# A change to a kernel

A Trainium2 kernel in Tile. Each change is traced through the code before it is run; then its result is given, and at the end why.

## The inputs

From the reference program:

~~~python
D_MODEL = 1024
BATCH = 1
SEQ = 256
DEPTH = 1
MEM_LEN = 256
EPS = 1e-6
S5_WIDTH = 512
S5_GROUP = 16
S5_GROUPS = S5_WIDTH // S5_GROUP
S5_STATE = 64
SGU_WIDTH = 1024
SGU_HEADS = 8
SGU_HEAD_DIM = SGU_WIDTH // SGU_HEADS
CHUNK = 128
XATTN_HEADS = 4
XATTN_HEAD_DIM = D_MODEL // XATTN_HEADS
D_FF = ((8 * D_MODEL // 3 + 255) // 256) * 256
OFF_U = S5_WIDTH
OFF_V = OFF_U + SGU_WIDTH
OFF_GA = OFF_V + SGU_WIDTH
OFF_GB = OFF_GA + D_MODEL
IN_COLS = OFF_GB + D_MODEL
DEPTH_2 = 2
HEAD_DIM = 64
NA_HEADS = 8
NA_WIDTH = NA_HEADS * HEAD_DIM
GRID_W = 64
NA_KH_MAX = 8
NA_KW = 16
NA_QCOLS = 16
NA_KCOLS = NA_QCOLS + NA_KW
SW_HEADS = 8
SW_KV_HEADS = 2
SW_GROUP = SW_HEADS // SW_KV_HEADS
SW_WIDTH = SW_HEADS * HEAD_DIM
SW_KV_WIDTH = SW_KV_HEADS * HEAD_DIM
SW_WINDOW = 128
SW_BLOCK = 128
ROT_DIM = HEAD_DIM // 4
ROPE_THETA = 500000.0
OFF_QNA = NA_WIDTH
OFF_KNA = 2 * NA_WIDTH
OFF_VNA = 3 * NA_WIDTH
OFF_QSW = OFF_VNA + SW_WIDTH
OFF_KSW = OFF_QSW + SW_KV_WIDTH
def setup_inputs(seed=0):
    out = dict(first_inputs(seed))
    for name, value in second_inputs(seed + 1).items():
        if name != "x":
            out[name + "_2"] = value
    return out
def setup_inputs(seed=0):
    import zlib
    import numpy as np
    out = dict(_drawn_inputs(seed))
    spreads = {}
    factors = {'mix_norm_g': 4.813,
     's5_lam_re': 64.0,
     's5_lam_im': 25.248,
     's5_log_step': 28.939,
     's5_b_re': 40.496,
     's5_b_im': 40.928,
     's5_c_re': 40.96,
     's5_c_im': 40.208,
     'sgu_ln_g': 8.0,
     'sgu_ln_b': 8.0,
     'sgu_bias': 7.67,
     'xattn_norm_g': 8.0,
     'mem_norm_g': 8.0,
     'ffn_norm_g': 4.039,
     'final_norm_g': 2.759,
     'emb_ln_g_2': 2.87,
     'emb_ln_b_2': 2.811,
     'b_gate_2': 8.0,
     'na_rpb_2': 8.0,
     'sw_sink_2': 8.0,
     'w_branch_na_2': 3.361,
     'w_branch_sw_2': 4.879,
     'w_out_2': 2.759}
    for name, (base, spread) in spreads.items():
        noise = np.random.default_rng([zlib.crc32(name.encode()), seed]).standard_normal(out[name].shape)
        drawn = base * np.exp(spread * noise) if base else spread * noise
        out[name] = __import__('jax').numpy.asarray(drawn.astype(out[name].dtype))
    for name, factor in factors.items():
        out[name] = (out[name] * factor).astype(out[name].dtype)
    return out
~~~

## The kernel

This version passes the check below. Parts that the changes do not touch are left out, as marked.

~~~python
import math
from contextlib import ExitStack
import numpy as np
import concourse.bass as bass
import concourse.tile as tile
from concourse import mybir
from concourse._compat import with_exitstack
from concourse.bass import ds
F32 = mybir.dt.float32
F32R = mybir.dt.float32r
BF = mybir.dt.bfloat16
I32 = mybir.dt.int32
AF = mybir.ActivationFunctionType
OP = mybir.AluOpType
AX = mybir.AxisListType
PSUM = bass.MemoryType.PSUM
DRAM = bass.MemoryType.DRAM
T = 256
NEG = -1e30
ALPHA = 4.0 ** 0.25
NFB = 7
VEC = ["mix_norm_g", "xattn_norm_g", "mem_norm_g", "ffn_norm_g", "final_norm_g",
# ... lines 23 to 25 left out
VCOL = {n: 8 * i for i, n in enumerate(VEC)}
@with_exitstack
def tile_net(ctx: ExitStack, tc: tile.TileContext, A):
    nc = tc.nc
    V, S, G, TE = nc.vector, nc.scalar, nc.gpsimd, nc.tensor
    tt, stt, tsc = V.tensor_tensor, V.scalar_tensor_tensor, V.tensor_scalar
    act = S.activation
    const = ctx.enter_context(tc.tile_pool(name="const", bufs=1))
    rawp = ctx.enter_context(tc.tile_pool(name="raw", bufs=4))
    wp = ctx.enter_context(tc.tile_pool(name="wp", bufs=4))
    big = ctx.enter_context(tc.tile_pool(name="big", bufs=9))
    sm = ctx.enter_context(tc.tile_pool(name="sm", bufs=2))
    ps_mm = ctx.enter_context(tc.tile_pool(name="ps_mm", bufs=4, space=PSUM))
    ps_sc = ctx.enter_context(tc.tile_pool(name="ps_sc", bufs=2, space=PSUM))
    ps_tr = ctx.enter_context(tc.tile_pool(name="ps_tr", bufs=2, space=PSUM))
    dram = ctx.enter_context(tc.tile_pool(name="dram", bufs=1, space=DRAM))
    def bigt(name, shape=(128, 8, 256), dt=F32):
        return big.tile(list(shape), dt, tag="big", name=name)
    vec = const.tile([128, 8 * len(VEC)], F32, name="vec")
    G.dma_start(vec, A["vec"])
    def col(name, k):
        return vec[:, VCOL[name] + k:VCOL[name] + k + 1]
    jp = const.tile([128, 128], I32, name="jp")
    G.iota(jp, pattern=[[1, 128]], base=0, channel_multiplier=-1)
    ident = const.tile([128, 128], F32, name="ident")
    tsc(ident, jp, 0.0, None, op0=OP.is_equal)
    ones = const.tile([128, 128], F32, name="ones")
    V.memset(ones, 1.0)
    nmean = const.tile([128, 128], F32, name="nmean")
    V.memset(nmean, -1.0 / 1024.0)
    def split(h, l, src, scale=None):
        if scale is None:
            act(h, src, AF.Copy)
            tt(l, src, h.bitcast(F32), op=OP.subtract)
        else:
            act(h, src, AF.Copy, scale=scale)
            stt(l, src, scale, h.bitcast(F32), op0=OP.mult, op1=OP.subtract)
    def load_w(ap, kt, cw, pool_cols=0, raw=None):
        n = kt * cw // 2
        if raw is None:
            raw = rawp.tile([128, 2048], F32, tag="raw", name="raw")
            nc.sync.dma_start(raw[:, :2 * n], ap)
        out = []
        for i in range(2):
            h = wp.tile([128, 1024], F32R, tag="wh", name="wh")
            l = wp.tile([128, 1024], F32R, tag="wl", name="wl")
            r = raw[:, i * n:(i + 1) * n]
            act(h[:, :n], r, AF.Copy)
            m = n - pool_cols
            tt(l[:, :m], r[:, :m], h[:, :m].bitcast(F32), op=OP.subtract)
            if pool_cols:
                G.tensor_tensor(out=l[:, m:n], in0=r[:, m:], in1=h[:, m:n].bitcast(F32), op=OP.subtract)
            out.append(tuple(t[:, :n].rearrange("p (k c) -> p k c", c=cw) for t in (h, l)))
        return out
    def cm_unit(w, x, kt, k0=0, out=None, start=True, stop=True):
        xh, xl = x
        no = w[0][0].shape[2] // 128
        if out is None:
            out = [ps_mm.tile([128, 2, 256], F32, tag="mm", name="mm") for _ in range((no + 1) // 2)]
        for k in range(kt):
            wh, wl = w[2 * k // kt]
            kk = k % (kt // 2)
            for o in range(no):
                dst = out[o // 2][:, o % 2, :]
                for i, (a, b) in enumerate(((wh, xh), (wh, xl), (wl, xh))):
                    TE.matmul(dst, a[:, kk, o * 128:(o + 1) * 128], b[:, k0 + k, :],
                              start=start and k == 0 and i == 0 and o % 2 == 0,
                              stop=stop and k == kt - 1 and i == 2, skip_group_check=True)
        return out
    def tm_unit(w, x, kt):
        xh, xl = x
        out = ps_mm.tile([128, 2, 256], F32, tag="mm", name="mm")
        for k in range(kt):
            wh, wl = w[2 * k // kt]
            kk = k % (kt // 2)
            for t in range(2):
                s = slice(t * 128, (t + 1) * 128)
                for i, (a, b) in enumerate(((xh, wh), (xl, wh), (xh, wl))):
                    TE.matmul(out[:, t, :], a[:, k, s], b[:, kk, :],
                              start=k == 0 and i == 0 and t == 0,
                              stop=k == kt - 1 and i == 2, skip_group_check=True)
        return out
    def rsqrt(v, n):
        h = sm.tile([128, 16], F32, tag="rq", name="rq", bufs=6)[:, :n]
        y = sm.tile([128, 16], F32, tag="rq", name="rq", bufs=6)[:, :n]
        a = sm.tile([128, 16], F32, tag="rq", name="rq", bufs=6)[:, :n]
        tsc(a.bitcast(I32), v.bitcast(I32), 1, None, op0=OP.logical_shift_right)
        tsc(y.bitcast(I32), a.bitcast(I32), -1, 0x5F3759DF, op0=OP.mult, op1=OP.add)
        tsc(h, v, -0.5, None, op0=OP.mult)
        for _ in range(3):
            tt(a, y, y, op=OP.mult)
            tt(a, a, h, op=OP.mult)
            stt(y, a, 1.5, y, op0=OP.add, op1=OP.mult)
        return y
    def tok_sums(acc):
        p = ps_tr.tile([128, 512], F32, tag="tr", name="tsum")
        for t in range(2):
            TE.matmul(p[:, t:t + 1], acc[:, t * 128:(t + 1) * 128], ones[:, 0:1], start=t == 0,
                      stop=True, skip_group_check=True)
        return p
    def bcast_tok(r):
        d = sm.tile([128, 2, 128], F32, tag="diag", name="diag", bufs=1)
        p = ps_tr.tile([128, 512], F32, tag="tr", name="bc")
        for t in range(2):
            tsc(d[:, t], ident, r[:, t:t + 1], None, op0=OP.mult)
            TE.matmul(p[:, t * 128:(t + 1) * 128], ones, d[:, t], start=t == 0, stop=True,
                      skip_group_check=True)
        return p[:, :256]
    def rs_of(acc, eps):
        p = tok_sums(acc)
        v = sm.tile([128, 2], F32, tag="var", name="var")
        tsc(v, p[:, 0:2], 1.0 / 1024.0, eps, op0=OP.mult, op1=OP.add)
        return rsqrt(v, 2)
    def over2(ap):
        return ap[:, None, :].to_broadcast([128, 2, 256])
    def square_acc(acc, chunk, c, eng=V):
        sq = sm.tile([128, 2, 256], F32, tag="t2", name="sq", bufs=6)
        act(sq, chunk, AF.Square)
        if c == 0:
            eng.tensor_tensor(out=acc, in0=sq[:, 0], in1=sq[:, 1], op=OP.add)
        else:
            for j in range(2):
                eng.tensor_tensor(out=acc, in0=acc, in1=sq[:, j], op=OP.add)
    def acc_tile():
        return sm.tile([128, 256], F32, tag="acc", name="acc", bufs=3)
    def rms_full(src, gname):
# ... lines 152 to 156 left out
        for c in range(4):
            n = sm.tile([128, 2, 256], F32, tag="t2", name="nrm", bufs=6)
# ... lines 159 to 163 left out
    class Residual:
        def __init__(self, h, gname):
            self.h, self.g = h, gname
            self.acc = acc_tile()
            self.xh, self.xl = bigt("xh", dt=F32R), bigt("xl", dt=F32R)
        def unit(self, c, p):
            ch = self.h[:, 2 * c:2 * c + 2]
            tt(ch, ch, p, op=OP.add)
            for k in (2 * c, 2 * c + 1):
                split(self.xh[:, k], self.xl[:, k], self.h[:, k], col(self.g, k))
            square_acc(self.acc, ch, c, G)
        def finish(self):
            self.rs = rs_of(self.acc, 1e-6)
            pb = bcast_tok(self.rs)
            self.rsB = sm.tile([128, 256], F32, tag="rsB", name="rsB", bufs=1)
            act(self.rsB, pb, AF.Copy)
    class Norm:
        def __init__(self, z, g, b):
            self.z, self.g, self.b = z, g, b
            self.acc = acc_tile()
            self.eh, self.el = bigt("eh", (128, 8, 258), F32R), bigt("el", (128, 8, 258), F32R)
            for i, n in enumerate((g, b)):
                v = vec[:, VCOL[n]:VCOL[n] + 8]
                act(self.eh[:, :, 256 + i], v, AF.Copy)
                tt(self.el[:, :, 256 + i], v, self.eh[:, :, 256 + i].bitcast(F32), op=OP.subtract)
        def unit(self, c):
            z = self.z
            for k in (2 * c, 2 * c + 1):
                split(self.eh[:, k, :256], self.el[:, k, :256], z[:, k], col(self.g, k))
            if c == 0:
                tt(self.acc, z[:, 0], z[:, 1], op=OP.add)
            else:
                for k in (2 * c, 2 * c + 1):
                    tt(self.acc, self.acc, z[:, k], op=OP.add)
        def center(self, pre=None):
            z, self.pre = self.z, pre
            pm = ps_tr.tile([128, 512], F32, tag="tr", name="mean")[:, :256]
            TE.matmul(pm, nmean, self.acc, start=True, stop=True)
            self.nmu = const2.tile([128, 256], F32, tag="nmu", name="nmu", bufs=1)
            act(self.nmu, pm, AF.Copy)
            acc2 = acc_tile()
            for c in range(4):
                ch = z[:, 2 * c:2 * c + 2]
                tt(ch, ch, over2(pm), op=OP.add)
                square_acc(acc2, ch, c, G)
            self.sums = tok_sums(acc2)
        def finish(self, eps=1e-5):
            z, p, pre = self.z, self.sums, self.pre
            v = sm.tile([128, 2], F32, tag="var", name="var")
# ... lines 213 to 215 left out
            else:
                r2 = sm.tile([128, 2], F32, tag="r2", name="r2")
# ... lines 218 to 223 left out
            self.rsB = sm.tile([128, 256], F32, tag="rsB", name="rsB", bufs=1)
# ... lines 225 to 233 left out
        def early(self, w, dst):
            out = [ps_mm.tile([128, 512], F32, tag="mm", name="mm") for _ in range(2)]
            for k in range(8):
                wh, wl = w[k // 4]
                for o in range(2):
                    for i, (a, b) in enumerate(((wh, self.eh), (wh, self.el), (wl, self.eh))):
                        TE.matmul(out[o][:, :258], a[:, k % 4, o * 128:(o + 1) * 128], b[:, k, :],
                                  start=k == 0 and i == 0, stop=k == 7 and i == 2)
            c = const2.tile([128, 2, 2], F32, tag="wgb", name="wgb", bufs=8)
# ... lines 243 to 246 left out
        def settle(self, dst, c):
            for o in range(2):
                stt(dst[:, o], self.nmu, c[:, o, 0:1], dst[:, o], op0=OP.mult, op1=OP.add)
            tt(dst, dst, over2(self.rsB), op=OP.mult)
    def transpose4(srcs):
        p = ps_tr.tile([128, 4, 128], F32, tag="tr", name="tp")
        for i, s in enumerate(srcs):
            TE.transpose(p[:, i, :], s, ident)
        return p
# ... lines 256 to 262 left out
    for c in range(2):
        p = cm_unit(load_w(w_in[c], 8, 256), n, 8)[0]
        s5.take(c, p)
    s5.load_u()
# ... lines 267 to 269 left out
    zs = sm.tile([128, 2, 4], F32, tag="zs", name="zs", bufs=1)
    for c in range(4):
        p = tm_unit(load_w(w_in[6 + c], 8, 256), n, 8)
        for t in range(2):
            act(zv[:, t, c * 256:(c + 1) * 256], p[:, t], AF.Gelu_apprx_tanh,
# ... lines 275 to 280 left out
    bias_b, gB, bB = sg[:, 1], sb[:, 0], sb[:, 1]
    for dst, nm in ((gB, "sgu_ln_g"), (bB, "sgu_ln_b"), (bias_b, "sgu_bias")):
        G.dma_start(dst, bass.AP(tensor=A[nm].tensor, offset=A[nm].offset, ap=[[0, 128], [1, 1024]]))
    mu = sm.tile([128, 2], F32, tag="mu", name="mu")
    V.tensor_reduce(out=mu, in_=zs, op=OP.add, axis=AX.X)
    tsc(mu, mu, 1.0 / 1024.0, None, op0=OP.mult)
    ss = sm.tile([128, 2], F32, tag="var", name="ss")
    ss2 = sm.tile([128, 2, 2], F32, tag="var4", name="ss2")
    for t in range(2):
        tsc(zv[:, t], zv[:, t], mu[:, t:t + 1], None, op0=OP.subtract)
        for q in range(2):
            junk = sm.tile([128, 512], F32, tag="t2", name="junk", bufs=6)
# ... lines 293 to 300 left out
    for c in range(4):
        p = cm_unit(load_w(w_in[2 + c], 8, 256), n, 8)[0]
        act(zu[:, 2 * c:2 * c + 2], p, AF.Gelu_apprx_tanh)
        step()
    def gate(i, nm):
        dst = bigt(nm)
        for c in range(4):
            p = cm_unit(load_w(w_in[10 + 4 * i + c], 8, 256), n, 8)[0]
            act(dst[:, 2 * c:2 * c + 2], p, AF.Tanh, scale=0.5)
            step()
        return dst
    yh, yl = bigt("yh", dt=F32R), bigt("yl", dt=F32R)
    for t in range(2):
        for q in range(2):
            p = ps_sc.tile([128, 4, 128], F32, tag="sc", name="sgu")
# ... lines 316 to 319 left out
            y = sm.tile([128, 4, 128], F32, tag="t2", name="sguy", bufs=6)
# ... lines 321 to 326 left out
    for c in range(4):
        p = cm_unit(load_w(A["w_proj_b"][c], 8, 256), (yh, yl), 8)[0]
        stt(mrg[:, 2 * c:2 * c + 2], gb[:, 2 * c:2 * c + 2], 1.0, p, op0=OP.add, op1=OP.mult)
        step()
# ... lines 331 to 335 left out
    for c in range(4):
        p = cm_unit(load_w(A["w_k"][c], 8, 256), mn, 8)[0]
        act(kT[:, 2 * c:2 * c + 2], p, AF.Copy)
        step()
    for c in range(4):
        p = tm_unit(load_w(A["w_v"][c], 8, 256), mn, 8)
        act(vm[:, :, c * 256:(c + 1) * 256], p, AF.Copy)
        step()
# ... lines 344 to 348 left out
    split(gh, gl, gy)
    ps = cm_unit(load_w(A["s5_w_glu"][0], 4, 512), (gh, gl), 4)
    ahl = bigt("ahl", dt=F32R)
    ah, al = ahl[:, 0:4], ahl[:, 4:8]
    for i in range(2):
        a = sm.tile([128, 2, 256], F32, tag="t2", name="glu", bufs=6)
# ... lines 355 to 364 left out
    for u in range(2):
        ps = cm_unit(load_w(A["w_proj_a"][u], 4, 512), (ah, al), 4)
        for i in range(2):
            c = 2 * u + i
            y = sm.tile([128, 2, 256], F32, tag="t2", name="pa", bufs=6)
# ... lines 370 to 373 left out
    for c in range(4):
        p = cm_unit(load_w(A["w_out"][c], 8, 256), (mh, ml), 8)[0]
        res.unit(c, p)
    res.finish()
    qT = bigt("qT")
    for c in range(4):
        p = cm_unit(load_w(A["w_q"][c], 8, 256), (res.xh, res.xl), 8)[0]
        tt(qT[:, 2 * c:2 * c + 2], p, over2(res.rsB), op=OP.mult)
    pT = bigt("pT", (128, 4, 2, 256))
    for t in range(2):
        for q in range(2):
            p = ps_sc.tile([128, 2, 256], F32, tag="sc", name="xs")
# ... lines 386 to 390 left out
            mx = sm.tile([128, 2], F32, tag="mx", name="mx")
            den = sm.tile([128, 2], F32, tag="den", name="den")
            V.tensor_reduce(out=mx, in_=p, op=OP.max, axis=AX.X)
            tsc(mx, mx, -1.0 / 16.0, None, op0=OP.mult)
            e = sm.tile([128, 2, 256], F32, tag="t2", name="xe", bufs=6)
# ... lines 396 to 405 left out
    for hd in range(4):
        p = ps_sc.tile([128, 2, 256], F32, tag="sc", name="xo")
# ... lines 408 to 413 left out
    for c in range(4):
        p = cm_unit(load_w(A["w_xo"][c], 8, 256), (oh, ol), 8)[0]
        res.unit(c, p)
    res.finish()
    const2 = ctx.enter_context(tc.tile_pool(name="const2", bufs=1))
    cosT = const2.tile([128, 256], F32, name="cosT")
    sinT = const2.tile([128, 256], F32, name="sinT")
    perm = const2.tile([128, 128], F32, name="perm")
    swm = const2.tile([128, 2, 256], F32, name="swm")
    nam = const2.tile([128, 64], F32, name="nam")
    sink = const2.tile([128, 2, 8], F32, name="sink")
    for dst, nm in ((cosT, "c_cos"), (sinT, "c_sin"), (perm, "c_perm"), (swm, "c_swm"), (nam, "c_nam")):
        G.dma_start(dst, A[nm])
    G.dma_start(sink, bass.AP(tensor=A["sink"].tensor, offset=A["sink"].offset, ap=[[0, 128], [1, 16]]))
    hb = const2.tile([128, 2, 16], F32, name="hb")
    tsc(hb.rearrange("p a b -> p (a b)"), vec[:, VCOL["b_gate_2.0a"]:VCOL["b_gate_2.0a"] + 32], 0.5, None,
        op0=OP.mult)
    def dense_ffn(wg, wu, wd1, wd2, x, rsB, finish, nrm=None):
        hh, hl = [], []
        early = {}
        if nrm is not None:
            for c in range(3):
                if c % 2 == 0:
                    raw = bigt("raw", (128, 4, 2, 256))
                for i, w in enumerate((wg, wu)):
                    d = raw[:, 2 * (c % 2) + i]
                    early[c, i] = d, nrm.early(load_w(w[c], 8, 256), d)
                if c == 0:
                    x = nrm.finish()
        for c in range(11):
# ... lines 444 to 447 left out
            g = sm.tile([128, 2, 256], F32, tag="t2", name="fg", bufs=6)
            u = sm.tile([128, 2, 256], F32, tag="t2", name="fu", bufs=6)
            if (c, 0) in early:
# ... lines 451 to 457 left out
                continue
            pg = cm_unit(load_w(wg[c], 8, 256), x, 8)[0]
            pu = cm_unit(load_w(wu[c], 8, 256), x, 8)[0]
            if rsB is not None:
                tt(g, pg, over2(rsB), op=OP.mult)
# ... lines 463 to 469 left out
        for c in range(4):
            ps = cm_unit(load_w(wd1[c, 0], 8, 256), (hh[0], hl[0]), 8, stop=False)
            cm_unit(load_w(wd1[c, 1], 8, 256), (hh[1], hl[1]), 8, out=ps, start=False, stop=False)
            cm_unit(load_w(wd2[c], 6, 256), (hh[2], hl[2]), 6, out=ps, start=False)
            finish(c, ps[0])
    acc_sq = acc_tile()
    norms = []
    def ffn1_fin(c, p):
        if c == 0:
            norms.append(Norm(h, "emb_ln_g_2", "emb_ln_b_2"))
        ch = h[:, 2 * c:2 * c + 2]
        tt(ch, ch, p, op=OP.add)
        square_acc(acc_sq, ch, c, G)
        for k in (2 * c, 2 * c + 1):
            act(h[:, k], h[:, k], AF.Copy, scale=col("final_norm_g", k))
        norms[0].unit(c)
    dense_ffn(A["w_gate"], A["w_up"], A["w_down1"], A["w_down2"], (res.xh, res.xl), res.rsB, ffn1_fin)
    nabp = ctx.enter_context(tc.tile_pool(name="nabp", bufs=2))
    def attention(qT, kT, ktile, v_of, bias, sink_of, yh, yl):
        po = [ps_sc.tile([128, 8, 64], F32, tag="sc", name="po") for _ in range(2)]
        den = sm.tile([128, 2, 8], F32, tag="aden", name="aden")
        def values(i, s, e):
            o = 2 * i + s
            tp = transpose4([e[:, t, m * 128:(m + 1) * 128] for t in range(2) for m in range(2)])
            pT = sm.tile([128, 4, 128], F32, tag="t2", name="pT", bufs=6)
            act(pT, tp, AF.Copy)
            for t in range(2):
                for m in range(2):
                    TE.matmul(po[t][:, o], pT[:, 2 * t + m], v_of(m, i, s), start=m == 0, stop=m == 1)
        last = None
        for i in range(4):
            for s in range(2):
                r, o = slice(s * 64, (s + 1) * 64), 2 * i + s
                p = ps_mm.tile([128, 2, 256], F32, tag="mm", name="as")
# ... lines 504 to 506 left out
                e = sm.tile([128, 2, 256], F32, tag="t2", name="ae", bufs=6)
                stt(e, p, 0.125, bias(i, s), op0=OP.mult, op1=OP.add)
                mx = sm.tile([128, 2], F32, tag="mx", name="mx")
# ... lines 510 to 512 left out
                else:
                    sk = sink_of(i, s)
                    tsc(mx, mx, sk, -1.0, op0=OP.max, op1=OP.mult)
                    es = sm.tile([128, 2], F32, tag="es", name="es")
# ... lines 517 to 527 left out
        for t in range(2):
            tk = slice(t * 128, (t + 1) * 128)
            o = sm.tile([128, 8, 64], F32, tag="t2", name="ao", bufs=6)
# ... lines 531 to 535 left out
    def nab(l):
        out = [nabp.tile([128, 4, 2, 256], F32, tag="nab", name="nab") for _ in range(2)]
        for i, bt in enumerate(out):
            G.dma_start(bt, A["rpb"][l, i])
            bf = bt.rearrange("p h t (r c) -> p (h t r) c", c=64)
            G.tensor_tensor(out=bf, in0=bf, in1=nam[:, None, :].to_broadcast([128, 32, 64]), op=OP.add)
        return out
    def mixer(l, x, nrm, bias, done):
# ... lines 544 to 547 left out
        kv, qr = (sm.tile([128, 2, 256], F32, tag="t2", name=n, bufs=6) for n in ("kv", "qr"))
        early = []
        for c, d in zip((0, 1, 2, 3, 8, 6), [qk[:, 2 * c:2 * c + 2] for c in range(4)] + [kv, qr]):
            early.append((d, nrm.early(load_w(w[c], 8, 256), d)))
            if c == 1:
                xs = nrm.finish()
# ... lines 554 to 558 left out
        for c in range(2):
            p = tm_unit(load_w(w[4 + c], 8, 256), xs, 8)
            act(vn[:, :, c * 256:(c + 1) * 256], p, AF.Copy)
        nhl = bigt("nhl", dt=F32R)
# ... lines 563 to 565 left out
        def rope(dst, src, n):
            p = ps_tr.tile([128, 2, 256], F32, tag="tr", name="rp")
            for j in range(n):
                TE.matmul(p[:, j], perm, src[:, j], start=j == 0, stop=True, skip_group_check=True)
            a = sm.tile([128, 2, 256], F32, tag="t2", name="ra", bufs=6)
            b = lambda t: t[:, None, :].to_broadcast([128, n, 256])
            tt(a[:, :n], p[:, :n], b(sinT), op=OP.mult)
            G.tensor_tensor(out=dst, in0=src, in1=b(cosT), op=OP.mult)
            tt(dst, dst, a[:, :n], op=OP.add)
# ... lines 575 to 580 left out
        next(att)
        p = cm_unit(load_w(w[7], 8, 256), xs, 8)[0]
        qr = sm.tile([128, 2, 256], F32, tag="t2", name="qr", bufs=6)
        act(qr, p, AF.Copy)
# ... lines 585 to 589 left out
        def both():
            yield from att
            yield from attention(qs, ks, lambda i: 0, lambda m, i, s: vs[:, m, s * 64:(s + 1) * 64],
                                 lambda i, s: swm, lambda i, s: sink[:, l, i + 4 * s:i + 4 * s + 1], sh, sl)
        steps = both()
        gt = [bigt("gt") for _ in range(2)]
        for i in range(2):
            for c in range(4):
                p = cm_unit(load_w(w[9 + 4 * i + c], 8, 256), xs, 8)[0]
                for j in range(2):
                    k = 2 * c + j
# ... lines 601 to 608 left out
        for u in range(2):
            ps = cm_unit(load_w(A["w_branch_na_2"][l, u], 4, 512), (nh, nl), 4)
            for i in range(2):
                c = 2 * u + i
                stt(mrg[:, 2 * c:2 * c + 2], gt[0][:, 2 * c:2 * c + 2], 1.0, ps[i], op0=OP.add, op1=OP.mult)
        for u in range(2):
            ps = cm_unit(load_w(A["w_branch_sw_2"][l, u], 4, 512), (sh, sl), 4)
            for i in range(2):
                c = 2 * u + i
                y = sm.tile([128, 2, 256], F32, tag="t2", name="my", bufs=6)
# ... lines 619 to 621 left out
        for c in range(4):
            p = cm_unit(load_w(A["w_out_2"][l, c], 8, 256), (mh, ml), 8)[0]
            ch = x[:, 2 * c:2 * c + 2]
            stt(ch, ch, ALPHA, p, op0=OP.mult, op1=OP.add)
# ... lines 626 to 630 left out
    def ln1_unit(c):
        if c == 0:
            ln.append(Norm(x, "ln1_g_2.0", "ln1_b_2.0"))
        ln[0].unit(c)
# ... lines 635 to 637 left out
    def ffn2_fin(c, p):
        if c == 0:
            ln.append(Norm(x, "ln2_g_2.0", "ln2_b_2.0"))
        ch = x[:, 2 * c:2 * c + 2]
        stt(ch, ch, ALPHA, p, op0=OP.mult, op1=OP.add)
        ln[1].unit(c)
    dense_ffn(A["ffn_w_gate_2"], A["ffn_w_up_2"], A["ffn_w_down1_2"], A["ffn_w_down2_2"], None, None, ffn2_fin, ln[0])
    ln[1].center()
    moe = Moe(tc, A, x, dict(bigt=bigt, sm=sm, load_w=load_w, split=split, ones=ones, ps_mm=ps_mm, ps_sc=ps_sc,
                             ps_tr=ps_tr, transpose4=transpose4, jp=jp, rawp=rawp, nabp=nabp, rsqrt=rsqrt, vec=vec),
              ctx)
    mixer(1, x, ln[1], bias, moe.unit)
    moe.run()
class S5:
    NG = 4
    def __init__(self, tc, A, dram, env):
        self.tc, self.nc, self.A = tc, tc.nc, A
        self.__dict__.update(env)
        self.st = ExitStack()
        self.p = self.st.enter_context(tc.tile_pool(name="s5", bufs=1))
        self.ud = dram.tile([4, 128, 256], F32, name="s5u")
        self.kd = dram.tile([32, 16, 240], F32, name="s5k")
        self.yd = dram.tile([32, 16, 8, 32], F32, name="s5y")
        self.u = self.p.tile([128, 4, 8, 32], F32, tag="s5A", name="s5_u")
    def close(self):
        self.st.close()
    def take(self, c, p):
        nc = self.nc
        for q in range(2):
            nc.scalar.activation(self.u[:, 2 * c + q], p[:, q].rearrange("p (k j) -> p j k", j=8), AF.Copy)
        nc.gpsimd.dma_start(self.ud[2 * c:2 * c + 2].rearrange("q p x -> p q x"),
                            self.u[:, 2 * c:2 * c + 2].rearrange("p q j k -> p q (j k)"))
    def exp(self, dst, x):
        V = self.nc.vector
# ... lines 672 to 687 left out
    def sincos(self, s, c, w):
        V = self.nc.vector
# ... lines 690 to 730 left out
    def t64(self, dt=F32):
        return self.p.tile([128, 64], dt, tag="s5t", name="s5t", bufs=11)
    def cmul(self, ore, oim, are, aim, bre, bim, shape):
        V = self.nc.vector
        n = int(np.prod(shape[1:]))
        t = [self.p.tile([128, 512], F32, tag="s5_tmp", name="s5cm", bufs=2) for _ in range(2)]
        f = lambda x: x[:shape[0], :n].rearrange("p (a b) -> p a b", a=shape[1])
        t0, t1 = f(t[0]), f(t[1])
        V.tensor_tensor(out=t0, in0=are, in1=bre, op=OP.mult)
        V.tensor_tensor(out=t1, in0=aim, in1=bim, op=OP.mult)
        V.tensor_tensor(out=ore, in0=t0, in1=t1, op=OP.subtract)
        V.tensor_tensor(out=t0, in0=are, in1=bim, op=OP.mult)
        V.tensor_tensor(out=t1, in0=aim, in1=bre, op=OP.mult)
        V.tensor_tensor(out=oim, in0=t0, in1=t1, op=OP.add)
    def prep(self):
        nc, V, G, p, A = self.nc, self.nc.vector, self.nc.gpsimd, self.p, self.A
        t = lambda nm: p.tile([128, 64], F32, name=nm)
        lr, li, ls = t("s5_lr"), t("s5_li"), t("s5_ls")
        for dst, nm in ((ls, "s5_ls"), (lr, "s5_lre"), (li, "s5_lim")):
            G.dma_start(dst, A[nm])
        self.Dd = p.tile([16, 32, 16], F32, name="s5_Dd")
        G.dma_start(self.Dd, A["s5_d"])
# ... lines 753 to 759 left out
        NP = 9
        Pr = p.tile([128, NP, 64], F32, tag="s5_QQ", name="s5_pr", bufs=2)
        Pi = p.tile([128, NP, 64], F32, tag="s5_PP", name="s5_pi")
# ... lines 763 to 783 left out
        self.sgn = p.tile([128, 1], F32, name="s5_sgn")
# ... lines 785 to 790 left out
        self.Lq = [p.tile([128, 64, 9], F32, name=f"s5_lq{i}") for i in range(2)]
# ... lines 792 to 799 left out
        E = [Eb[:, i] for i in range(2)]
        q = [p.tile([128, 1, 32], F32, name=f"s5_q{i}") for i in range(4)]
        self.r8 = p.tile([128, 32], F32, name="s5_r8")
# ... lines 803 to 828 left out
    def load_u(self):
        self.UY = self.bigt("s5_UY", (128, 2, 32, 32))
        uv = self.ud.rearrange("q (a c) (j k) -> j c (q a) k", c=16, j=8)
        for j in range(8):
            self.nc.scalar.dma_start(self.UY[j * 16:(j + 1) * 16, 0], uv[j])
    def weights(self, b):
        nc, p, V, G, NG = self.nc, self.p, self.nc.vector, self.nc.gpsimd, self.NG
        gs = slice(b * NG, (b + 1) * NG)
        ld = p.tile([128, 2, NG, 4, 16], F32, name="s5_bc")
# ... lines 838 to 842 left out
        E1, E2, En, x0 = (p.tile(shape, F32, name=f"s5_E{i}") for i in range(4))
# ... lines 844 to 851 left out
        QQ = p.tile([128, 2, NG, 9, 16], F32, tag="s5_QQ", name="s5_QQ", bufs=2)
        PP = p.tile([128, 2, NG, 8, 16], F32, tag="s5_PP", name="s5_PP")
        for dst, Z1, Z2, n in ((PP, E1, E2, 8), (QQ, C1, C2, 9)):
            e1 = V if n == 8 else G
            for d in range(2):
# ... lines 857 to 860 left out
                tmp = p.tile([128, NG, 9, 16], F32, tag="s5_tmp", name="s5_tmp", bufs=2)[:, :, :n]
# ... lines 862 to 865 left out
    def kernel_rows(self, b, QQ, En):
        nc, p, V, S, TE, NG = self.nc, self.p, self.nc.vector, self.nc.scalar, self.nc.tensor, self.NG
        gs = slice(b * NG, (b + 1) * NG)
        kf = self.ps_sc.tile([16, NG, 8, 16], F32, tag="sc", name="kf")
        kb = self.ps_sc.tile([16, NG, 8, 16], F32, tag="sc", name="kb")
# ... lines 871 to 875 left out
        Kc = p.tile([16, NG, 15, 16], F32, name="s5_Kc")
# ... lines 877 to 881 left out
    def chunk_sums(self, b, PP):
        p, S, TE, NG = self.p, self.nc.scalar, self.nc.tensor, self.NG
        PT = p.tile([128, NG, 2, 2, 64], F32, tag="s5_PT", name="s5_PT")
        for gg in range(0, NG, 2):
            pt = self.ps_tr.tile([128, 2, 2, 128], F32, tag="tr", name="s5pt")
# ... lines 887 to 891 left out
        X = self.ps_tr.tile([128, 2, NG, 32], F32, tag="tr", name="s5X")
# ... lines 893 to 897 left out
    def scan(self, b, X):
# ... lines 899 to 902 left out
        z = [p.tile(shape, F32, tag=f"s5_z{i}", name=f"s5_z{i}") for i in range(2)]
        y = [p.tile(shape, F32, name=f"s5_y{i}") for i in range(2)]
        mul = lambda o, a, c, e=V: e.tensor_tensor(out=o, in0=a, in1=c, op=OP.mult)
        R = p.tile(shape, F32, name="s5_R")
# ... lines 907 to 921 left out
        SS = p.tile([128, 2, NG, 32], F32, name="s5_SS")
        v = [p.tile(shape, F32, tag=f"s5_{"zzvv"[i]}{i}", name=f"s5_v{i}") for i in range(4)]
# ... lines 924 to 938 left out
    def from_states(self, b, QQ, SS):
        S, TE, NG = self.nc.scalar, self.nc.tensor, self.NG
        yq = self.ps_tr.tile([128, NG, 32], F32, tag="tr", name="s5yq")
        fl = lambda x: x.rearrange("p a b -> p (a b)")
        for g in range(NG):
            TE.matmul(yq[:, g], fl(QQ[:, 0, g, 1:9]), SS[:, 0, g], start=g == 0, stop=False, skip_group_check=True)
            TE.matmul(yq[:, g], fl(QQ[:, 1, g, 0:8]), SS[:, 1, g], start=False, stop=True, skip_group_check=True)
        S.activation(self.UY[:, 1, b * NG:(b + 1) * NG], yq, AF.Copy)
    def steps(self):
        nb = 32 // self.NG
        W = {0: self.weights(0)}
        yield
        for b in range(nb):
            QQ, PP, En = W.pop(b)
            X = self.chunk_sums(b, PP)
            if b + 1 < nb:
# ... lines 955 to 957 left out
            SS = self.scan(b, X)
            yield
            self.from_states(b, QQ, SS)
            yield
        nc, p, V, S, TE = self.nc, self.p, self.nc.vector, self.nc.scalar, self.nc.tensor
        yv = self.yd.rearrange("g c j k -> j c g k")
        gy = self.UY[:, 1]
        for hb in range(2):
            MT = [self.p.tile([128, 8, 128], F32, tag="s5A", name="s5_MT"),
                  self.p.tile([128, 8, 128], F32, tag="s5_PT", name="s5_MT")]
            for i in range(2):
                g0 = 16 * hb + 8 * i
                for j in range(8):
                    src = self.kd[g0:g0 + 8, :, (7 - j) * 16:(7 - j) * 16 + 128].rearrange("g c x -> c g x")
                    (S if j % 2 else nc.gpsimd).dma_start(MT[i][16 * j:16 * j + 16], src)
            ym = self.ps_tr.tile([128, 16, 32], F32, tag="tr", name="s5ym")
            for g in range(16):
                TE.matmul(ym[:, g], MT[g // 8][:, g % 8], self.UY[:, 0, 16 * hb + g], start=g == 0, stop=True,
                          skip_group_check=True)
            o = gy[:, 16 * hb:16 * hb + 16]
            V.tensor_tensor(out=o, in0=o, in1=ym, op=OP.add)
            S.activation(o, o, AF.Gelu_apprx_tanh)
            yield
        for j in range(8):
            (S if j % 2 else nc.gpsimd).dma_start(yv[j], gy[16 * j:16 * j + 16])
        self.y = p.tile([128, 4, 256], F32, tag="s5_PP", name="s5_yout")
        nc.gpsimd.dma_start(self.y, self.yd.rearrange("(q a) c j k -> (a c) q (j k)", q=4))
class Moe:
    def __init__(self, tc, A, x, env, ctx):
        self.tc, self.nc, self.A, self.x = tc, tc.nc, A, x
        self.__dict__.update(env)
        self.mp = ctx.enter_context(tc.tile_pool(name="moe", bufs=1))
    def tile(self, shape, nm, dt=F32):
        return self.mp.tile(list(shape), dt, name=nm)
    def setup(self):
        nc, A, vec = self.nc, self.A, self.vec
        V, TE = nc.vector, nc.tensor
        rt = self.tile([128, 8, 8], "rt")
        nc.gpsimd.dma_start(rt, A["router"])
        self.bef = self.tile([128, 8, 8], "bef")
        nc.gpsimd.dma_start(self.bef, A["c_bef"])
        self.rgb = self.tile([128, 8, 2, 8], "rgb")
        for i, n in enumerate(("ln1_g_2.1", "ln1_b_2.1")):
            v = vec[:, VCOL[n]:VCOL[n] + 8, None].to_broadcast([128, 8, 8])
            V.tensor_tensor(out=self.rgb[:, :, i], in0=rt, in1=v, op=OP.mult)
        p = self.ps_tr.tile([128, 512], F32, tag="tr", name="rs")
        for k in range(8):
            TE.matmul(p[:, :16], self.ones, self.rgb[:, k].rearrange("p a b -> p (a b)"), start=k == 0, stop=k == 7)
        self.rsum = self.tile([128, 2, 8], "rsum")
        V.tensor_copy(self.rsum.rearrange("p a b -> p (a b)"), p[:, :16])
        self.gb = self.gain_shift(1)
    def gain_shift(self, l):
        t = self.nabp.tile([128, 2, 1024], F32, tag="nab", name="gb")
        for i, n in enumerate((f"ln{l}_g_2", f"ln{l}_b_2")):
            a = self.A[f"t_{n}"]
            self.nc.gpsimd.dma_start(t[:, i], bass.AP(tensor=a.tensor, offset=a.offset, ap=[[0, 128], [1, 1024]]))
        return t
    def unit(self, c):
        if c == 0:
            self.setup()
            self.z = self.bigt("z", (128, 2, 1024))
            self.zs = self.tile([128, 2, 4, 6], "zs")
            self.ahead = {}
            for i in range(7):
                nm, fb, u = ("moe_gate", "moe_up")[i // 2 % 2], i // 4, i % 2
                if i < 5:
                    raw = self.bigt("raw", (128, 2048))
                elif i == 5:
                    raw = self.mp.tile([128, 2048], F32, name="raw")
                else:
                    raw = self.nabp.tile([128, 2048], F32, tag="nab", name="raw")
                self.ahead[nm, 0, fb, u] = raw
                self.nc.sync.dma_start(raw, self.A[nm][0, fb, u])
            self.lg = self.ps_sc.tile([128, 512], F32, tag="sc", name="lg")
        for k in (2 * c, 2 * c + 1):
            for t in range(2):
                self.nc.tensor.matmul(self.lg[:, 8 * t:8 * t + 8], self.x[:, k, t * 128:(t + 1) * 128], self.rgb[:, k, 0],
                                      start=k == 0 and t == 0, stop=k == 7, skip_group_check=True)
        tp = self.transpose4([self.x[:, 2 * c + j, t * 128:(t + 1) * 128] for t in range(2) for j in range(2)])
        for t in range(2):
            p = tp[:, 2 * t:2 * t + 2].rearrange("p a b -> p (a b)")
            self.nc.vector.bn_stats(out=self.zs[:, t, c], in_=p)
            self.nc.scalar.activation(self.z[:, t, c * 256:(c + 1) * 256], p, AF.Copy)
    def stats(self, parts):
        V, sm = self.nc.vector, self.sm
        mv = sm.tile([128, 2, 2], F32, tag="mv", name="mv")
        for t in range(2):
            V.bn_aggr(out=mv[:, t], in_=parts[:, t])
        v = sm.tile([128, 2], F32, tag="var", name="var")
        V.tensor_scalar(v, mv[:, :, 1], 1e-5, None, op0=OP.add)
        rs = self.rsqrt(v, 2)
        nmu, nmr = (sm.tile([128, 2], F32, tag=n, name=n) for n in ("mu", "nmr"))
        V.tensor_scalar(nmu, mv[:, :, 0], -1.0, None, op0=OP.mult)
        V.tensor_tensor(out=nmr, in0=nmu, in1=rs, op=OP.mult)
        return nmu, rs, nmr
    def route(self, nmu, rs):
        nc = self.nc
        V, S, TE, m = nc.vector, nc.scalar, nc.tensor, self.tile
        tt, stt, tsc, act = V.tensor_tensor, V.scalar_tensor_tensor, V.tensor_scalar, S.activation
        p = self.lg
        L = m([128, 2, 8], "L")
        for t in range(2):
            stt(L[:, t], self.rsum[:, 0], nmu[:, t:t + 1], p[:, 8 * t:8 * t + 8], op0=OP.mult, op1=OP.add)
            stt(L[:, t], L[:, t], rs[:, t:t + 1], self.rsum[:, 1], op0=OP.mult, op1=OP.add)
        rank, cmp = m([128, 2, 8], "rank"), m([128, 2, 8, 2, 8], "cmp")
        for t in range(2):
            a = L[:, t, None, :].to_broadcast([128, 8, 8])
            b = L[:, t, :, None].to_broadcast([128, 8, 8])
            tt(cmp[:, t, :, 0], a, b, op=OP.is_gt)
            tt(cmp[:, t, :, 1], a, b, op=OP.is_equal)
            tt(cmp[:, t, :, 1], cmp[:, t, :, 1], self.bef, op=OP.mult)
        V.tensor_reduce(out=rank.rearrange("p a b -> p (a b)"), in_=cmp.rearrange("p t e a b -> p (t e) (a b)"),
                        op=OP.add, axis=AX.X)
        sel = m([128, 2, 8], "sel", BF)
        tsc(sel, rank, 1.5, None, op0=OP.is_lt)
        p = self.ps_tr.tile([128, 512], F32, tag="tr", name="ps")
        tri, ones = self.tri, self.ones_b
        TE.matmul(p[:, 0:8], tri, sel[:, 0], start=True, stop=True)
        TE.matmul(p[:, 8:16], tri, sel[:, 1], start=True, stop=False)
        TE.matmul(p[:, 8:16], ones, sel[:, 0], start=False, stop=True)
        pc = self.ps_tr.tile([128, 512], F32, tag="tr", name="pc")
        TE.matmul(pc[:, 0:8], ones, sel[:, 0], start=True, stop=False)
        TE.matmul(pc[:, 0:8], ones, sel[:, 1], start=False, stop=True)
        pos, cnt = m([128, 2, 8], "pos"), m([128, 8], "cnt")
        stt(pos.rearrange("p a b -> p (a b)"), p[:, 0:16], 1.0, sel.rearrange("p a b -> p (a b)"),
            op0=OP.add, op1=OP.mult)
        tsc(pos, pos, -1.0, None, op0=OP.add)
        V.tensor_copy(cnt, pc[:, 0:8])
        self.ci, cm = m([128, 1], "ci", I32), m([128, 1], "cm")
        V.tensor_reduce(out=cm, in_=cnt, op=OP.max, axis=AX.X)
        V.tensor_copy(self.ci, cm)
        mx, wt = m([128, 2], "mxl"), m([128, 2, 8], "wt")
        V.tensor_reduce(out=mx, in_=L, op=OP.max, axis=AX.X)
        tsc(mx, mx, -1.0, None, op0=OP.mult)
        for t in range(2):
            act(wt[:, t], L[:, t], AF.Exp, bias=mx[:, t:t + 1])
        tt(wt, wt, sel, op=OP.mult)
        V.tensor_reduce(out=mx, in_=wt, op=OP.add, axis=AX.X)
        V.reciprocal(out=mx, in_=mx)
        tt(wt, wt, mx[:, :, None].to_broadcast([128, 2, 8]), op=OP.mult)
        self.pos, self.wt = pos, wt
    def apply(self, z, nmr, rs, gb, sink):
        V, S, G = self.nc.vector, self.nc.scalar, self.nc.gpsimd
        for q in range(2):
            for t in range(2):
                cs = slice(q * 512, (q + 1) * 512)
                zz = z[:, t, cs]
                S.activation(zz, zz, AF.Identity, scale=rs[:, t:t + 1], bias=nmr[:, t:t + 1])
                V.tensor_tensor(out=zz, in0=zz, in1=gb[:, 0, cs], op=OP.mult)
                V.tensor_tensor(out=zz, in0=zz, in1=gb[:, 1, cs], op=OP.add)
                sink(t, cs, zz)
    def gather(self, e, pool, tag):
        nc, sm, pos = self.nc, self.sm, self.pos
        V, TE, act = nc.vector, nc.tensor, nc.scalar.activation
        oh = sm.tile([128, 2, 256], F32R, tag="t2", name="oh", bufs=6)
        for t in range(2):
            for s in range(2):
                V.tensor_scalar(oh[:, t, s * 128:(s + 1) * 128], self.io, pos[:, t, e + s:e + s + 1], None,
                                op0=OP.is_equal)
        gh, gl = self.bigt("xgh", dt=F32R), self.bigt("xgl", dt=F32R)
        gain, shift = ((lambda k, n=n: self.vec[:, VCOL[n] + k:VCOL[n] + k + 1]) for n in ("ln1_g_2.1", "ln1_b_2.1"))
        for k in range(8):
            p = pool.tile([128, 512], F32, tag=tag, name="gp")[:, :256]
            for i, src in enumerate((self.xth, self.xtl)):
                for t in range(2):
                    TE.matmul(p, src[:, t, k * 128:(k + 1) * 128], oh[:, t], start=i == 0 and t == 0,
                              stop=i == 1 and t == 1)
            v = sm.tile([128, 256], F32, tag="t2", name="gv", bufs=6)
            act(gh[:, k], p, AF.Identity, scale=gain(k), bias=shift(k))
            if k % 2:
                act(v, p, AF.Identity, scale=gain(k), bias=shift(k))
            else:
                V.tensor_scalar(v, p, gain(k), shift(k), op0=OP.mult, op1=OP.add)
            V.tensor_tensor(out=gl[:, k], in0=v, in1=gh[:, k].bitcast(F32), op=OP.subtract)
        out = []
        for s in range(2):
            c = slice(s * 128, (s + 1) * 128)
            pt = self.transpose4([oh[:, t, c].bitcast(F32) for t in range(2)])
            ot = self.mp.tile([128, 256], F32R, tag="oht", name="oht", bufs=4)
            act(ot, pt[:, 0:2].rearrange("p a b -> p (a b)"), AF.Copy)
            pw = self.ps_tr.tile([128, 512], F32, tag="tr", name="pw")
            for t in range(2):
                TE.matmul(pw[:, 0:1], oh[:, t, c].bitcast(F32), self.wt[:, t, e + s:e + s + 1], start=t == 0,
                          stop=t == 1)
            ws = sm.tile([128, 1], F32, tag="ws", name="ws", bufs=4)
            V.tensor_copy(ws, pw[:, 0:1])
            out.append((gh[:, :, c], gl[:, :, c], ot, ws))
        return out
    PC = 256
    def down(self, y, hT, e, fb):
        TE = self.nc.tensor
        hh, hl = hT
        for u in range(2):
            w = self.load_w(self.A["moe_down"][e, fb, u], 2, 1024, self.PC)
            for k in range(2):
                wh, wl = w[k]
                f = 2 * u + k
                for o in range(2):
                    cs = slice(o * 512, (o + 1) * 512)
                    for i, (a, b) in enumerate(((hh, wh), (hl, wh), (hh, wl))):
                        TE.matmul(y[o], a[:, f, :], b[:, 0, cs], start=fb == 0 and f == 0 and i == 0,
                                  stop=fb == NFB - 1 and f == 3 and i == 2)
    def finish(self, xg, y):
        TE = self.nc.tensor
        gh, gl, ot, ws = xg
        yh = self.mp.tile([128, 1024], F32R, tag="t4", name="yh", bufs=2)
        yl = self.mp.tile([128, 1024], F32R, tag="t4", name="yl", bufs=2)
        for o in range(2):
            cs = slice(o * 512, (o + 1) * 512)
            self.split(yh[:, cs], yl[:, cs], y[o], ws)
            for t in range(2):
                tk = slice(t * 128, (t + 1) * 128)
                p = self.ps_tr.tile([128, 512], F32, tag="tr", name="sp")
                TE.matmul(p, ot[:, tk], yh[:, cs], start=True, stop=False)
                TE.matmul(p, ot[:, tk], yl[:, cs], start=False, stop=True)
                self.nc.vector.tensor_tensor(out=self.acc[:, t, cs], in0=self.acc[:, t, cs], in1=p, op=OP.add)
    def hidden(self, xg, e, fb):
        TE, sm, act, V = self.nc.tensor, self.sm, self.nc.scalar.activation, self.nc.vector
        gh, gl, ot, ws = xg
        ps = []
        for nm in ("moe_gate", "moe_up"):
            p = self.ps_mm.tile([128, 512], F32, tag="mm", name="gu")
            for u in range(2):
                w = self.load_w(self.A[nm][e, fb, u], 4, 512, self.PC, self.ahead.pop((nm, e, fb, u), None))
                for k in range(4):
                    wh, wl = w[k // 2]
                    for j, (a, b) in enumerate(((gh, wh), (gl, wh), (gh, wl))):
                        TE.matmul(p, a[:, 4 * u + k], b[:, k % 2], start=u == 0 and k == 0 and j == 0,
                                  stop=u == 1 and k == 3 and j == 2)
            ps.append(p)
        v = sm.tile([128, 512], F32, tag="t2", name="mv", bufs=6)
        act(v, ps[0], AF.Silu)
        V.tensor_tensor(out=v, in0=v, in1=ps[1], op=OP.mult)
        tp = self.transpose4([v[:, q * 128:(q + 1) * 128] for q in range(4)])
        hh = sm.tile([128, 4, 128], F32R, tag="t2", name="mhh", bufs=6)
        hl = sm.tile([128, 4, 128], F32R, tag="t2", name="mhl", bufs=6)
        self.split(hh, hl, tp)
        return hh, hl
    def run(self):
        nc, A, z, sm, m = self.nc, self.A, self.z, self.sm, self.tile
        V, S, act = nc.vector, nc.scalar, nc.scalar.activation
        self.tri, self.ones_b = m([128, 128], "tri", BF), m([128, 128], "ones_b", BF)
        V.memset(self.ones_b, 1.0)
        V.tensor_scalar(self.tri, self.jp, 0.0, None, op0=OP.is_gt)
        self.io = m([128, 128], "io")
        nc.gpsimd.iota(self.io, pattern=[[1, 128]], base=0, channel_multiplier=0,
                       allow_small_or_imprecise_dtypes=True)
        nmu, rs, nmr = self.stats(self.zs)
        self.xth, self.xtl = self.bigt("xth", (128, 2, 1024), F32R), self.bigt("xtl", (128, 2, 1024), F32R)
        self.route(nmu, rs)
        for q in range(2):
            for t in range(2):
                cs = slice(q * 512, (q + 1) * 512)
                zz = z[:, t, cs]
                V.tensor_scalar(zz, zz, rs[:, t:t + 1], nmr[:, t:t + 1], op0=OP.mult, op1=OP.add)
# ... lines 1213 to 1222 left out
        xgs, ys, hT = {}, {}, {}
        blocks = [(e, fb) for e in range(8) for fb in range(NFB)]
        for i in range(len(blocks) + 1):
            if i < len(blocks):
                e, fb = blocks[i]
                if i == 0 or (e % 2 == 1 and fb == 3 and e < 7):
                    e0 = 0 if i == 0 else e + 1
                    xgs[e0], xgs[e0 + 1] = self.gather(e0, *((self.ps_mm, "mm") if i == 0 else (self.ps_tr, "tr")))
                hT[i] = self.hidden(xgs[e], e, fb)
            if i > 0:
                e, fb = blocks[i - 1]
                if fb == 0:
                    ys[e] = [self.ps_sc.tile([128, 512], F32, tag="sc", name="yd") for _ in range(2)]
                self.down(ys[e], hT.pop(i - 1), e, fb)
                if fb == NFB - 1:
                    self.finish(xgs.pop(e), ys.pop(e))
        r = nc.values_load(self.ci[0:1, 0:1], min_val=0, max_val=T)
        with self.tc.If(r > 128):
# ... lines 1241 to 1250 left out
def late_slots(e, nc, A, bigt, sm, mp, rawp, ps_mm, ps_sc, ps_tr, transpose4, io, pos, wt, xth, xtl, acc, vec):
    V, S, TE = nc.vector, nc.scalar, nc.tensor
    tt, act = V.tensor_tensor, S.activation
    pe = sm.tile([128, 2, 2], F32, tag="rq", name="pe", bufs=6)
# ... lines 1255 to 1257 left out
    oh = sm.tile([128, 2, 128], F32, tag="t2", name="loh", bufs=6)
# ... lines 1259 to 1261 left out
    for k in range(8):
        p = ps_tr.tile([128, 512], F32, tag="tr", name="lgp")[:, :128]
# ... lines 1264 to 1271 left out
    ot = mp.tile([128, 256], F32, tag="oht", name="lot", bufs=4)
    act(ot, pt[:, 0:2].rearrange("p a b -> p (a b)"), AF.Copy)
    pw = ps_tr.tile([128, 512], F32, tag="tr", name="lpw")
    for t in range(2):
        TE.matmul(pw[:, 0:1], oh[:, t], pe[:, 1, t:t + 1], start=t == 0, stop=t == 1)
    ws = sm.tile([128, 1], F32, tag="ws", name="lws", bufs=4)
    V.tensor_copy(ws, pw[:, 0:1])
    def load(nm, fb, u, kt):
        raw = rawp.tile([128, 2048], F32, tag="raw", name="raw")
        nc.sync.dma_start(raw, A[nm][ds(e, 1), fb, u].rearrange("a p k c -> p (a k c)"))
        return raw.rearrange("p (k c) -> p k c", k=kt)
    y = [ps_sc.tile([128, 512], F32, tag="sc", name="lyd") for _ in range(2)]
    for fb in range(NFB):
        ps = []
        for nm in ("moe_gate", "moe_up"):
            p = ps_mm.tile([128, 512], F32, tag="mm", name="lgu")
            for u in range(2):
                w = load(nm, fb, u, 4)
                for k in range(4):
                    TE.matmul(p, g[:, 4 * u + k], w[:, k], start=u == 0 and k == 0, stop=u == 1 and k == 3)
            ps.append(p)
        v = sm.tile([128, 512], F32, tag="t2", name="lmv", bufs=6)
# ... lines 1294 to 1296 left out
        hT = sm.tile([128, 4, 128], F32, tag="t2", name="lmh", bufs=6)
        act(hT, tp, AF.Copy)
        for u in range(2):
            w = load("moe_down", fb, u, 2)
            for k in range(2):
                for o in range(2):
                    TE.matmul(y[o], hT[:, 2 * u + k], w[:, k, o * 512:(o + 1) * 512],
                              start=fb == 0 and u == 0 and k == 0, stop=fb == NFB - 1 and u == 1 and k == 1)
    ys = mp.tile([128, 1024], F32, tag="t4", name="lyh", bufs=2)
    for o in range(2):
        act(ys[:, o * 512:(o + 1) * 512], y[o], AF.Copy, scale=ws)
    for t in range(2):
        for o in range(2):
            cs = slice(o * 512, (o + 1) * 512)
            p = ps_tr.tile([128, 512], F32, tag="tr", name="lsp")
            TE.matmul(p, ot[:, t * 128:(t + 1) * 128], ys[:, cs], start=True, stop=True)
            tt(acc[:, t, cs], acc[:, t, cs], p, op=OP.add)
def units(w, kt, cw):
    K, N = w.shape
    return np.ascontiguousarray(
        w.reshape(K // (128 * kt), kt, 128, N // cw, cw).transpose(3, 0, 2, 1, 4))
def layout(i):
# ... lines 1319 to 1369 left out
    w = lambda a: a[0].reshape(8, 2, 4, 128, NFB, 512).transpose(0, 4, 1, 3, 2, 5)
    d["moe_gate"], d["moe_up"] = w(i["moe_w_gate_2"]), w(i["moe_w_up_2"])
    d["moe_down"] = i["moe_w_down_2"][0].reshape(8, NFB, 2, 2, 128, 1024).transpose(0, 1, 2, 4, 3, 5)
    d["router"] = i["moe_router_2"][0].reshape(8, 128, 8).transpose(1, 0, 2)
    inv = (1.0 / (500000.0 ** (np.arange(0, 16, 2, dtype=f) / f(16)))).astype(f)
# ... lines 1375 to 1389 left out
    d["c_nam"] = np.tile(np.where(ok, 0.0, NEG).astype(f), (2, 1))
    d["c_bef"] = np.broadcast_to(np.tril(np.ones((8, 8), f), -1)[None], (128, 8, 8))
    return {k: np.ascontiguousarray(v, dtype=f) for k, v in d.items()}
def kernel(**inputs):
# ... lines 1394 to 1397 left out
    A, feed = {}, {}
    for k, v in arrays.items():
        feed[f"in_{k}"] = v
        A[k] = nc.dram_tensor(f"in_{k}", v.shape, mybir.dt.from_np(v.dtype), kind="ExternalInput").ap()
    A["out"] = nc.dram_tensor("out_0_dram", (T, 1024), F32, kind="ExternalOutput").ap()
# ... lines 1403 to 1408 left out
~~~

## The check

Each version is built for the chip and then run in the instruction-level simulator with its race detector on. The run must end, and the outputs must be finite and agree with the reference within bounds. A version can fail by a data race, a semaphore race, a deadlock, NaN or inf, wrong values, a read of memory that it has not written, or a refusal by the build. The simulator fills memory that was never written with NaN and refuses most reads of bytes that still belong to an earlier tile. Tile gives a tile its slot at its first write; tiles of one tag take their slots in the order in which the code first writes them, while other ready work may be reordered; a deadlock over slots is found when the kernel is built.

## Change 1, to the kernel above

~~~diff
--- before.py
+++ after.py
@@ -1018,14 +1018,15 @@
             self.z = self.bigt("z", (128, 2, 1024))
             self.zs = self.tile([128, 2, 4, 6], "zs")
             self.ahead = {}
-            for i in range(7):
-                nm, fb, u = ("moe_gate", "moe_up")[i // 2 % 2], i // 4, i % 2
+            for i, key in enumerate([("moe_gate", 1, 0), ("moe_gate", 1, 1), ("moe_up", 1, 0), ("moe_up", 1, 1),
+                                     ("moe_down", 0, 0), ("moe_down", 0, 1), ("moe_gate", 2, 0)]):
                 if i < 5:
                     raw = self.bigt("raw", (128, 2048))
                 elif i == 5:
                     raw = self.mp.tile([128, 2048], F32, name="raw")
                 else:
                     raw = self.nabp.tile([128, 2048], F32, tag="nab", name="raw")
+                nm, fb, u = key
                 self.ahead[nm, 0, fb, u] = raw
                 self.nc.sync.dma_start(raw, self.A[nm][0, fb, u])
             self.lg = self.ps_sc.tile([128, 512], F32, tag="sc", name="lg")
@@ -1148,7 +1149,7 @@
         TE = self.nc.tensor
         hh, hl = hT
         for u in range(2):
-            w = self.load_w(self.A["moe_down"][e, fb, u], 2, 1024, self.PC)
+            w = self.load_w(self.A["moe_down"][e, fb, u], 2, 1024, self.PC, self.ahead.pop(("moe_down", e, fb, u), None))
             for k in range(2):
                 wh, wl = w[k]
                 f = 2 * u + k
~~~

### Trace

1. Hunks in order.
 - `unit`, at `c == 0`: the computed keys become a list of seven. The seven buffers keep their order: five `big` tiles, one `mp` tile, one `nabp` tile of tag `nab`. `nm, fb, u = key` moves below the allocation.
 - `down`: `load_w` gains a fifth argument, `self.ahead.pop(("moe_down", e, fb, u), None)`.
 - No shape, pool or PSUM tile is added. Indirectly, rawp use by `hidden(0,0)`, `hidden(0,1)`, `down(0,0)` and `hidden(0,2)` changes.

2. Which keys does the old loop give? For i=0..6 the old formula gives gate(0,0), gate(0,1), up(0,0), up(0,1), gate(1,0), gate(1,1), up(1,0). The new list gives gate(1,0), gate(1,1), up(1,0), up(1,1), down(0,0), down(0,1), gate(2,0). `fb` stays at most 2, below NFB = 7, and `u` at most 1.

3. Does a down block fit `raw`, and is its order inside the partition what `load_w` expects? The layout is `reshape(8, NFB, 2, 2, 128, 1024).transpose(0, 1, 2, 4, 3, 5)`, so `A["moe_down"][0, 0, u]` is [128, 2, 1024], 2048 floats per partition. Gate blocks are [128, 4, 512], also 2048. `load_w(…, 2, 1024, …)` has n = 2*1024//2 = 1024. Without `raw` it issues the same `nc.sync.dma_start(raw[:, :2 * n], ap)` into [128, 2048]. The prefetch writes the same bytes in the same order; `raw[:, 0:1024]` is k=0 and `raw[:, 1024:2048]` is k=1. Both halves are written before either is read.

4. Do the pops meet the stored names? Storage is `self.ahead[nm, 0, fb, u]`, with `nm, fb, u = key` ahead of it in the same trip.
 - Trip i=0: `hidden(xgs[0], 0, 0)` pops ("moe_gate",0,0,0) and three siblings; all give None, so `raw is None` leads to rawp and a DMA with the right AP.
 - Trip i=1: `hidden` with fb=1 pops all four fb=1 tiles; then `down(…, 0, 0)` pops both down tiles.
 - Trip i=2: `hidden` with fb=2 pops gate u=0 and gets None for the other three; `down` with fb=1 gets None.
 - Trip i=10 (e=1, fb=3) and the last, i=56 (only `down(7, 6)`): the dictionary is empty, every pop gives None.
 No tile can serve the wrong block, as each DMA uses the same `nm`, `fb`, `u` as its key.

5. The `big` pool has 9 slots, and the five raws there now live longer: the fifth, down(0,0), until `down` in trip 1. Could a later `bigt` wait on them for ever? `gather(0)` first writes `xgh` and `xgl` in trip 0, before any `hidden`. In the old version, too, all five raws were unread at that point, since their first reader was `hidden(0,0)`. The set live at that peak is therefore unchanged. The next printed `bigt` is in `gather(2)` at i=10, after every pop. Lines 1213 to 1222 are left out but stand before the loop, when all five are unread under both orders.

6. The `nab` tag has 2 slots: `gb`, then the seventh raw. The raw is now released by `hidden(0,2)` rather than `hidden(0,1)`. Printed code between those two calls, `down(0,0)` included, takes no `nab` tile. Any third `nab` tile in the omitted lines of `run` stands either before the loop, where the raw is unread in both versions, or after it, where it has been read. The extension by one block cannot form a new cycle in the printed lines.

7. Could the four new rawp loads stall? rawp has 4 slots and `load_w` reads each raw with ScalarE, VectorE and GpSimd before the next use. The sync DMAs for trip 0 follow the mixer's in code order, and their slots are freed by earlier `load_w` splits that do not need `hidden(0,0)`. The prefetch DMAs themselves stay at the same place and wait for the same slots. `wh`/`wl` are written in the same sequence as before, as `load_w` runs for each block regardless.

8. Are the new readers ordered after the DMA? In `down`, `act(h[:, :n], r, AF.Copy)`, the VectorE subtract on 768 columns and the GpSimd subtract on `r[:, 768:]` read Tile tiles, so Tile places the waits on the DMA. Input operands stay F32 in SBUF, legal for all three; GpSimd touches no PSUM. The Trainium skill's DMA page counts data as landed only at the full semaphore increment, which Tile's generated wait supplies.

9. Weighing: values match block by block, space is unchanged, and no wait loop appears. The riskiest new access is `down(0,0)` reading the fifth `big` tile and the `mp` tile; it closes with `self.ahead[nm, 0, fb, u] = raw` and the DMA on the next line with the same indices. The remaining doubt is the omitted part of `run`. The forecast is a pass.

Verdict before the run: it passes the check (chance of passing: 94 in 100).

### Result

The version deadlocked.

~~~text
DeadlockException: Deadlock detected!
Tile wh_13560 (needed by I-13562, InstActivation from kernel.py::73) is waiting for a slot of tag 'wh' (without tag= or offset=, a tile's tag is its name) of pool 'wp' (bufs=4); all of that tag's slots are held by wh_13511, wh_13516, wh_13535, wh_13540.
Tile raw_13838 (needed by I-13839, InstDMACopy from kernel.py::67) is waiting for a slot of tag 'raw' (without tag= or offset=, a tile's tag is its name) of pool 'raw' (bufs=4); all of that tag's slots are held by raw_13558, raw_13582, raw_13789, raw_13814.
Tile xgl_13415 (needed by I-13424, InstTensorTensor from kernel.py::1132) is waiting for a slot of tag 'big' of pool 'big' (bufs=9); all of that tag's slots are held by raw_13049, raw_13051, raw_13053, raw_13055, raw_13057, xgh_13414, xth_13326, xtl_13327, z_13047.
Tile gv_13475 (needed by I-13477, InstTensorScalarPtr from kernel.py::1131) is waiting for a slot of tag 't2' of pool 'sm' (bufs=6); all of that tag's slots are held by gv_13421, gv_13430, gv_13439, gv_13448, gv_13457, gv_13466.
If the tiles on a line above must be live at the same time, raise bufs= for their tag or give some of them another tag.
  line 1404, in kernel: with tile.TileContext(nc, schedule_with_timeline_sim=True) as tc:
~~~

## Trying a fix

The message shows xgl_13415 waiting for `big`: its nine slots hold five raws, z_13047, xth_13326, xtl_13327 and xgh_13414. The old keys put gate(0,0) and gate(0,1) in `big`. Their `load_w` reads need nothing from `gather`, so they could run ahead and free two slots. The new key list makes all five raws wait for later blocks. The four `wh` slots fill with two halves each of gate(0,0) and gate(0,1), loaded through rawp; their matmuls need `xgl`. Thus wh_13560 waits, and no `big` raw is read. The full `raw` and `t2` tags follow. A repair must leave one `big` raw among the first two blocks, or one fewer there. Putting gate(0,0) first and dropping gate(2,0) keeps seven prefetches, all of fb=1 and both down blocks.

~~~diff
--- before.py
+++ after.py
@@ -1019,6 +1019,6 @@
             self.zs = self.tile([128, 2, 4, 6], "zs")
             self.ahead = {}
-            for i, key in enumerate([("moe_gate", 1, 0), ("moe_gate", 1, 1), ("moe_up", 1, 0), ("moe_up", 1, 1),
-                                     ("moe_down", 0, 0), ("moe_down", 0, 1), ("moe_gate", 2, 0)]):
+            for i, key in enumerate([("moe_gate", 0, 0), ("moe_gate", 1, 0), ("moe_gate", 1, 1), ("moe_up", 1, 0),
+                                     ("moe_up", 1, 1), ("moe_down", 0, 0), ("moe_down", 0, 1)]):
                 if i < 5:
                     raw = self.bigt("raw", (128, 2048))
~~~

The first `load_w` of `hidden(0,0)` reads the first `big` raw into two of the four `wh` slots without needing `gather`. That releases one slot, exactly what `xgl` lacks. The other four raws plus z, xth, xtl, xgh and xgl make nine. The down raws sit in `mp` and `nab`; both are read in trip 1. Space is unchanged. The remaining risk is the slack of one slot instead of two, and an ordering in left-out lines; a pass is likely. Chance of passing: 91 in 100.

The patched version passed the check.

The run confirms that reading gate(0,0) early frees a slot in time for `xgl`; the patched version was not run on a chip. The patch cures the fault for the check and gives up the prefetch of gate(2,0). "A repair must leave one `big` raw among the first two blocks, or one fewer there" is too strict: a tenth `big` slot would also break this wait, if SBUF has room. The "slack of one slot" is none: one is freed and one needed.

## Why change 1 failed

Tiles of one tag are first written in code order, and a full tag gives out no slot until an earlier tile's last use. `gather(0)` brings `big` to ten tiles for `bufs=9`, before and after the change. Before it, the splits of gate(0,0) and gate(0,1) protected the lines: they read two `big` raws and filled `wh` and `wl` exactly, with no matmul needed.

On a chip. The build stops while the instructions are being ordered, so no program exists and nothing reaches a chip.

The trace in hindsight. Step 5 went wrong. It said "The set live at that peak is therefore unchanged" and took that as enough, without counting the peak against `bufs=9` or asking which raw can be released before `xgl` exists.

The step also took code order for the order of events: it assumed that nothing of `hidden(0,0)` runs before `gather` ends, though its first `load_w` splits need no gathered tile.

Step 7 passed over the same place: "`wh`/`wl` are written in the same sequence as before". The sequence is unchanged, but after the change the first four writes read rawp tiles and release nothing in `big`. `wp` with `bufs=4`, the key list and `(gl, wh)` in `hidden` would have shown this. That `z` still holds a slot is named by the message. Step 9 carried the error on with "no wait loop appears".

To carry over. When tiles that hold slots of a tag are given to later readers, count the tag's peak against `bufs`; where it exceeds it, check that the reader which releases a slot can run before the waiting tile exists, within the slots of every tag that reader writes.
